# A change to a kernel

A Trainium2 kernel in Tile. Each change is traced through the code before it is run; then its result is given, and at the end why.

## The inputs

From the reference program:

~~~python
D_MODEL = 1024
BATCH = 1
SEQ = 256
DEPTH = 1
SB_WIDTH = D_MODEL // 2
SB_HEAD_DIM = 64
SB_HEADS = SB_WIDTH // SB_HEAD_DIM
SB_BLOCK = 128
HGRN_WIDTH = D_MODEL // 2
HGRN_HEAD_DIM = 128
HGRN_HEADS = HGRN_WIDTH // HGRN_HEAD_DIM
HGRN_CHUNK = 64
N_EXPERTS = 32
TOP_K = 4
D_FF = D_MODEL
SWIGLU_ALPHA = 1.702
SWIGLU_LIMIT = 7.0
EXPERT_BLOCK = 128
DEEPNORM_ALPHA = (2 * DEPTH) ** 0.25
DEEPNORM_BETA = (8 * DEPTH) ** -0.25
LN_EPS = 1e-5
RMS_EPS = 1e-6
IN_SPLITS = (SB_WIDTH, SB_WIDTH, SB_WIDTH, HGRN_WIDTH, HGRN_WIDTH, HGRN_WIDTH, HGRN_WIDTH, D_MODEL, D_MODEL)
IN_WIDTH = sum(IN_SPLITS)
GRID_W = 64
HEAD_DIM = 64
NA_HEADS = D_MODEL // 256
NA_WIDTH = NA_HEADS * HEAD_DIM
NA_KR_MAX = 8
NA_KC = 16
MLA_HEADS = D_MODEL // 128
MLA_NOPE = 64
MLA_ROPE = 32
MLA_V = 64
MLA_Q_RANK = 384
MLA_KV_RANK = 256
MLA_WIDTH = MLA_HEADS * MLA_V
ROPE_THETA = 10000.0
Q_BLOCK = 128
CONV_WIDTH = D_MODEL // 4
CONV_K = 3
D_MIX = NA_WIDTH + MLA_WIDTH + CONV_WIDTH
EPS = 1e-6
def setup_inputs(seed=0):
    out = dict(first_inputs(seed))
    for name, value in second_inputs(seed + 1).items():
        if name != "x":
            out[name + "_2"] = value
    return out
def setup_inputs(seed=0):
    import zlib
    import numpy as np
    out = dict(_drawn_inputs(seed))
    spreads = {}
    factors = {'hgrn_lb_logits': 8.0,
     'hgrn_norm_g': 6.514,
     'router_b': 6.779,
     'expert_b_up': 8.0,
     'expert_b_down': 8.0,
     'norm1_g_2': 3.602,
     'norm2_g_2': 3.8,
     'na_q_g_2': 8.0,
     'na_k_g_2': 8.0,
     'na_rpb_2': 8.0,
     'mla_q_a_g_2': 8.0,
     'mla_kv_a_g_2': 4.115,
     'mla_qn_g_2': 8.0,
     'mla_kn_g_2': 8.0,
     'mla_qr_g_2': 8.0,
     'mla_kr_g_2': 8.0,
     'conv_b_2': 64.0,
     'out_norm_g_2': 3.978}
    for name, (base, spread) in spreads.items():
        noise = np.random.default_rng([zlib.crc32(name.encode()), seed]).standard_normal(out[name].shape)
        drawn = base * np.exp(spread * noise) if base else spread * noise
        out[name] = __import__('jax').numpy.asarray(drawn.astype(out[name].dtype))
    for name, factor in factors.items():
        out[name] = (out[name] * factor).astype(out[name].dtype)
    return out
~~~

## The kernel

This version passes the check below. Parts that the changes do not touch are left out, as marked.

~~~python
import math
from contextlib import ExitStack, contextmanager
import numpy as np
import concourse.bass as bass
import concourse.tile as tile
from concourse import mybir
from concourse._compat import with_exitstack
F32 = mybir.dt.float32
F32R = mybir.dt.float32r
I32 = mybir.dt.int32
AF = mybir.ActivationFunctionType
OP = mybir.AluOpType
PSUM = bass.MemoryType.PSUM
P = 128
T = 256
D = 1024
# ... lines 17 to 21 left out
NE = 32
CAP = 64
def _const_blocks():
    i = np.arange(P)
    s, t = i[:, None], i[None, :]
    b = {}
    b["ident"] = (s == t)
    b["slt"] = (s < t)
    b["negtri"] = -1.0 * (s >= t)
    b["cap"] = np.where(s < t, 3.0e38, -BIG)
    levels, smask = [], []
    for l in range(NL):
        same = (s >> l) == (t >> l)
        levels.append(same & np.where((t >> l) & 1, s <= t, s > t))
        smask.append(((t >> l) == (s >> l) + 1) & (((s >> l) & 1) == 0))
    g = (s >> 6) == (t >> 6)
    b["grp"] = g / 64.0
    n96 = np.arange(96)[None, :]
    w64 = np.arange(64)[None, :]
    c0 = np.clip((s & 63) - 8, 0, 48)
    ok = (w64 >= c0) & (w64 < c0 + 16)
    b["naok"] = ok
# ... lines 44 to 49 stand in the diff
    for k, v in b.items():
        v = np.asarray(v, np.float32)
        out.append(v)
        at[k] = (off, v.shape[1])
        off += v.shape[1]
    return np.ascontiguousarray(np.concatenate(out, 1)), at
CONSTS, CAT = _const_blocks()
NSMALL = CAT["smask"][0]
_COLS = [("hng", 4), ("c", 8), ("n1g", 8), ("n2g", 8), ("naq", 1), ("nak", 1), ("qag", 3), ("kvag", 2), ("qcat", 1),
         ("kcat", 1), ("convw", 6), ("convb", 2), ("ong", 8), ("bada", 48), ("l1g", 8), ("l1b", 8), ("l2g", 8), ("l2b", 8)]
# ... lines 60 to 64 left out
def pack_cols(I):
    def c(a):
        return np.ascontiguousarray(np.asarray(a).reshape(-1, P).T)
    def rows(*parts):
        v = np.concatenate([np.asarray(p).reshape(-1) for p in parts])
        return np.concatenate([v, np.zeros(P - v.size, v.dtype)]).reshape(P, 1)
    nq, nk = np.asarray(I["na_q_g_2"])[0], np.asarray(I["na_k_g_2"])[0]
    cols = [c(I["hgrn_norm_g"]), c(I["c_2"]), c(I["norm1_g_2"]), c(I["norm2_g_2"]), rows(nq, nq), rows(nk, nk),
            c(I["mla_q_a_g_2"]), c(I["mla_kv_a_g_2"]), rows(I["mla_qn_g_2"], np.ones(32, np.float32)),
            rows(I["mla_kn_g_2"], np.ones(32, np.float32)), c(I["conv_w_2"]), c(I["conv_b_2"]), c(I["out_norm_g_2"]),
# ... lines 75 to 80 stand in the diff
    i = np.arange(64)
    dc = np.clip(i[None, :] - i[:, None] + 15, 0, 30)
    return np.ascontiguousarray(np.asarray(rpb)[0][:, 4:11][:, :, dc].transpose(2, 0, 1, 3))
class Env:
    pass
def rsqrt(nc, dst, ms, eps, t, scale=1.0):
    nc.vector.tensor_scalar(t, ms, scale, eps, op0=OP.mult, op1=OP.add)
    nc.scalar.activation(dst, t, AF.Ln)
    last = nc.scalar.activation(dst, dst, AF.Exp, scale=-0.5)
# ... lines 90 to 92 left out
def split(nc, pool, src, tag, hi_eng="act", lo_eng="dve"):
    hi = pool.tile(list(src.shape), F32R, name=tag + "h")
    lo = pool.tile(list(src.shape), F32R, name=tag + "l")
    split_into(nc, hi, lo, src, hi_eng, lo_eng)
    return hi, lo
def split_into(nc, hi, lo, src, hi_eng="act", lo_eng="dve"):
    if hi_eng == "act":
        nc.scalar.activation(hi, src, AF.Copy)
# ... lines 101 to 105 left out
    e.tensor_tensor(lo, src, hi, op=OP.subtract)
# ... lines 107 to 111 left out
def after(tc, *insts):
    with ExitStack() as ctx:
        for i in insts:
            ctx.enter_context(tc.issue_after(i.ins))
        yield
def setup(ctx, tc, A):
    nc = tc.nc
    E = Env()
    E.nc, E.tc = nc, tc
    E.w2, E.turn = None, 0
    E.w = ctx.enter_context(tc.tile_pool(name="w", bufs=NW))
    E.c = ctx.enter_context(tc.tile_pool(name="c", bufs=1))
    nc.scalar.preload_act_table_set("natural_log_exp_and_others")
    E.ident = E.c.tile([P, P], F32, name="ident")
    nc.sync.dma_start(E.ident, A["consts"][:, 0:P])
    E.cols = E.c.tile([P, NCOL], F32, name="cols")
    nc.sync.dma_start(E.cols, A["cols"])
    return E
def colv(E, name, i=0, n=1, r=slice(None)):
    o = COL[name][0] + i
    return E.cols[r, o:o + n]
def unit(E, src):
    nc = E.nc
    if E.w2 is not None:
        i = E.turn % (NW + NW2)
        E.turn += 1
        pool, name = (E.w2, "u2") if i < NW2 else (E.w, "u")
    else:
        pool, name = E.w, "u"
    u = pool.tile(list(src.shape), F32, name=name)
    nc.sync.dma_start(u, src)
    return u
class Weights:
    def __init__(self, E, pool, srcs):
        self.E, self.pool, self.srcs, self.at, self.done, self.units = E, pool, srcs, 0, [], []
    def load(self, n):
        while len(self.units) < min(n, len(self.srcs)):
            self.units.append(unit(self.E, self.srcs[len(self.units)].rearrange("(k p) c -> p k c", p=P)))
    def ahead(self, n, lo_eng="dve"):
        self.load(n)
        while len(self.done) < min(n, len(self.srcs)):
            u = self.units[len(self.done)]
            self.done.append(self.split(u, u.shape[1], (u.shape[1] + 1) // 2, lo_eng))
# ... lines 155 to 157 left out
    def __call__(self, src):
        i = self.at
        assert str(src) == str(self.srcs[i])
        self.at += 1
# ... lines 162 to 165 left out
    E.nc.sync.dma_start(t, bass.AP(tensor=src.tensor, offset=src.offset, ap=[[0, P], [1, n]]))
    return t
class LayerNorm:
    def __init__(self, E, tm):
        self.E, self.tm = E, tm
        self.st = tm.tile([P, 2, 4, 6], F32, name="lnst", bufs=1)
# ... lines 172 to 175 left out
        nc, tm = self.E.nc, self.tm
# ... lines 177 to 185 left out
    def normal(self, h, a, c):
        return self.E.nc.vector.tensor_scalar(h[:, a, c], h[:, a, c], self.mu[:, a:a + 1], self.rs[:, a:a + 1],
                                       op0=OP.subtract, op1=OP.mult)
def phase_a(E, A, open_h1, experts):
    nc, tc = E.nc, E.tc
    with ExitStack() as ctx:
        al = ctx.enter_context(tc.tile_pool(name="al", bufs=1))
        sp2 = ctx.enter_context(tc.tile_pool(name="asp", bufs=4))
        tm = ctx.enter_context(tc.tile_pool(name="atm", bufs=2))
        pp = ctx.enter_context(tc.tile_pool(name="aps", bufs=2, space=PSUM))
# ... lines 196 to 270 left out
        ps = pp.tile([P, 4, P], F32, name="one")
# ... lines 272 to 302 left out
            e = tm.tile([P, 2, T], F32, name="sg")
# ... lines 304 to 312 left out
            e = tm.tile([P, 2, T], F32, name="sg")
# ... lines 314 to 395 left out
        def st_l(hp):
# ... lines 397 to 402 left out
            for b in (0, 256):
                nc.vector.tensor_tensor(z[:, :, b:b + P], z[:, :, b:b + P],
                                        K["cap"][:, None, :].to_broadcast([P, 2, P]), op=OP.min)
            nc.scalar.activation(s_, z[:, :, :384], AF.Exp)
        def st_v(hp):
            u = S[hp]
            po = pp.tile([P, 512], F32, name="one")
            for hh in range(2):
                h = 2 * hp + hh
                r = slice(hh * 64, hh * 64 + 64)
                nc.tensor.matmul(po[r, :T], sv[:, 0, h * 64:h * 64 + 64], u[:, hh, 0:256], start=True, stop=False)
                nc.tensor.matmul(po[r, P:T], sv[:, 1, h * 64:h * 64 + 64], u[:, hh, 256:384], start=False, stop=True)
            split_into(nc, osh[:, hp], osl[:, hp], po[:, :T])
        M = Modulation(E, A, ((0, 2048),), lambda n: tm.tile([P, 512], F32, name=n, tag="sg"))
# ... lines 417 to 419 left out
        levf = unit(E, A["consts"][:, CAT["lev"][0]:])
# ... lines 421 to 430 left out
        nc.scalar.activation(skT[:, 0:2], proj_t(SK), AF.Copy)
# ... lines 432 to 434 left out
        nc.scalar.activation(skT[:, 2:4], proj_t(SK + 256), AF.Copy)
# ... lines 436 to 440 left out
        nc.scalar.activation(sqT[:, 0:2], proj_t(SQ), AF.Copy, scale=0.125)
# ... lines 442 to 444 left out
        nc.scalar.activation(sqT[:, 2:4], proj_t(SQ + 256), AF.Copy, scale=0.125)
# ... lines 446 to 456 left out
        def gate_g(i, ps):
            e = tm.tile([P, 2, T], F32, name="sg")
# ... lines 459 to 474 left out
        wsplit.load(wsplit.at + 4)
        ectx.close()
        h1 = open_h1()
        al2 = ctx.enter_context(tc.tile_pool(name="al2", bufs=1))
        def mod_step(n=1):
            for _ in range(n):
# ... lines 481 to 487 left out
        def branch(name, oh, ol, i):
            w = wsplit(name[:, i * 512:(i + 1) * 512])
            pss = [pp.tile([P, 2, T], F32, name="pj") for _ in range(2)]
            for j in range(4):
                for k in range(4):
                    mm3(nc, pss[j // 2][:, j % 2], w(k, slice(j * P, (j + 1) * P)), (oh[:, k], ol[:, k]),
# ... lines 494 to 502 left out
        for i in range(2):
            ee = []
            for jj in range(2):
                e = tm.tile([P, 2, T], F32, name="sg")
                sigm(e, proj_t(GH + (2 * i + jj) * 256))
                ee.append(e)
# ... lines 509 to 511 left out
                nc.sync.dma_start(x, xsrc)
                ln = LayerNorm(E, E.c)
            for jj, ps in enumerate(branch(hgw, ogh, ogl, i)):
                c = slice(i * 4 + 2 * jj, i * 4 + 2 * jj + 2)
                nc.vector.tensor_tensor(ee[jj], ps, ee[jj], op=OP.mult)
# ... lines 517 to 523 stand in the diff
        def h_turn(i):
            ps = pp.tile([P, 2, T], F32, name="one")
            for j in range(2):
                for a in range(2):
                    nc.tensor.transpose(ps[:, j, a * P:(a + 1) * P], h1[:, a, (2 * i + j) * P:(2 * i + j + 1) * P],
                                        E.ident)
            hTs[i] = tm.tile([P, 2, T], F32, name="hTr", tag="sg")
            nc.scalar.activation(hTs[i], ps, AF.Copy)
# ... lines 532 to 536 left out
        for i in range(4):
            cs = slice(i * 256, (i + 1) * 256)
            w = wsplit(wo[:, cs])
            if i == 3:
                X.load_up(0)
                X.load_up(1, NW + NW2 - 8)
# ... lines 543 to 551 left out
            if i == 3:
                M.turn(pp, "one")
# ... lines 554 to 560 left out
        lt = tm.tile([P, T], F32, name="lt", tag="sg")
        nc.scalar.activation(lt, pl, AF.Copy)
        ps = pp.tile([P, 2, NE], F32, name="pj")
        for a in range(2):
            nc.tensor.matmul(ps[:, a], lt[:, a * P:(a + 1) * P], X.fold, start=(a == 0), stop=(a == 1))
        ln.scales()
        X.logits(ps, ln)
# ... lines 568 to 574 stand in the diff
        self.rw = pool.tile([P, 8, NE], F32, name="rw")
        nc.sync.dma_start(self.rw, A["router_w"][0].rearrange("(k p) e -> p k e", p=P))
        self.rb = row_bcast(E, pool, A["router_b"], NE, "rb")
# ... lines 578 to 585 stand in the diff
        nc.gpsimd.memset(rc[:, P:], 1.0)
        self.slt, self.ones = rc[:, :P], rc[:, P:]
        self.it = pool.tile([P, CAP], F32, name="it")
        nc.gpsimd.iota(self.it, pattern=[[1, CAP]], base=0, channel_multiplier=0, allow_small_or_imprecise_dtypes=True)
        self.scan = pool.tile([P, 2, NE], F32, name="scan")
        nc.gpsimd.memset(self.scan, 1.0)
        nc.gpsimd.memset(self.scan[:, :, 0:1], 0.0)
        self.fold = pool.tile([P, NE], F32, name="fold")
        nc.vector.tensor_reduce(self.fold, E.ident.rearrange("p (g e) -> p e g", g=4), op=OP.add,
                                axis=mybir.AxisListType.X)
    def fold_ln(self, pp, tag):
        nc, E = self.E.nc, self.E
        nc.vector.tensor_tensor(self.grw, self.rw, colv(E, "l1g", 0, 8)[:, :, None].to_broadcast([P, 8, NE]),
                                op=OP.mult)
        ps = pp.tile([P, 2, NE], F32, name=tag)
        for k in range(8):
            nc.tensor.matmul(ps[:, 0], self.ones, self.grw[:, k], start=(k == 0), stop=False)
        for k in range(8):
            nc.tensor.matmul(ps[:, 1], colv(E, "l1b", k).to_broadcast([P, P]), self.rw[:, k], start=False,
# ... lines 605 to 607 left out
    def logits(self, z, ln):
        nc = self.E.nc
        for a in range(2):
            d = self.lg[:, a]
            nc.vector.scalar_tensor_tensor(d, self.cr[:, 0], ln.mu[:, a:a + 1], z[:, a], op0=OP.mult, op1=OP.subtract)
            nc.vector.scalar_tensor_tensor(d, d, ln.nrs[:, a:a + 1], self.cr[:, 1], op0=OP.mult, op1=OP.add)
    def load_up(self, e, n=8):
        u = self.up_u.setdefault(e, [])
        while len(u) < n:
# ... lines 617 to 624 stand in the diff
    m8 = rp.tile([P, 2, 8], F32, name="m8")
    for a in range(2):
        nc.vector.max(m8[:, a], lg[:, a])
    def bc(t):
        return t.to_broadcast([P, 2, NE])
    gt = rp.tile([P, 2, NE], F32, name="gt")
    eq = rp.tile([P, 2, NE], F32, name="eq")
    cur = rp.tile([P, 2, NE], F32, name="cur")
    cnt = rp.tile([P, 2, 1], F32, name="cnt")
    nc.vector.tensor_tensor(gt, lg, bc(m8[:, :, 3:4]), op=OP.is_gt)
    nc.vector.tensor_tensor(eq, lg, bc(m8[:, :, 3:4]), op=OP.is_equal)
    nc.vector.tensor_reduce(cnt, gt, op=OP.add, axis=mybir.AxisListType.X)
    flat = lambda t: t.rearrange("p a e -> p (a e)")
    nc.vector.tensor_tensor_scan(flat(cur), flat(X.scan), flat(eq), 0.0, op0=OP.mult, op1=OP.add)
    sel = rp.tile([P, 2, NE], F32, name="sel")
    nc.vector.tensor_tensor(cur, cur, bc(cnt), op=OP.add)
    nc.vector.tensor_scalar(cur, cur, 4.0, None, op0=OP.is_le)
    nc.vector.tensor_tensor(eq, eq, cur, op=OP.mult)
# ... lines 643 to 649 stand in the diff
    nc.tensor.matmul(tot, X.ones, sel[:, 0], start=True, stop=False)
    nc.tensor.matmul(tot, X.ones, sel[:, 1], start=False, stop=True)
    nc.vector.tensor_tensor(gates, lg, bc(m8[:, :, 0:1]), op=OP.subtract)
    gexp = nc.scalar.activation(gates, gates, AF.Exp)
    def counted():
        nc.vector.scalar_tensor_tensor(pos, ps, 1.0, sel, op0=OP.add, op1=OP.mult)
        nc.vector.tensor_scalar(pos, pos, -1.0, None, op0=OP.add)
    def rest():
        nc.vector.tensor_tensor(gates, gates, sel, op=OP.mult)
# ... lines 659 to 667 stand in the diff
        nc.vector.scalar_tensor_tensor(over, pos, float(CAP), gates, op0=OP.is_ge, op1=OP.mult)
    return gexp, selected, counted, rest
def phase_b(E, A, X, acc):
    nc, tc = E.nc, E.tc
    up_u, dn_u, bup, it = X.up_u, X.dn_u, X.bup, X.it
    with ExitStack() as ctx:
        b1 = ctx.enter_context(tc.tile_pool(name="b1", bufs=1))
        pp = ctx.enter_context(tc.tile_pool(name="bps", bufs=1, space=PSUM))
        R = Env()
        R.hh = hh = b1.tile([P, 2, D], F32R, name="hh")
# ... lines 678 to 684 stand in the diff
        lnb = row_bcast(E, rp, A["ln1_b"], D, "lnb")
        bdn = b1.tile([NE, D], F32, name="bdn")
        nc.sync.dma_start(bdn, A["expert_b_down"][0])
        loaded = load_late(E, A, b1)
        gexp, selected, counted, rest = route(E, X, rp, pp, R)
        parts = [(a, slice(i * 512, (i + 1) * 512)) for i in range(2) for a in range(2)]
        for a, c in parts:
            last = nc.scalar.activation(hh[:, a, c], acc[:, a, c], AF.Identity, bias=X.ln.shift[:, a:a + 1],
                                        scale=X.ln.rs[:, a:a + 1])
        def normal(behind, i):
            with after(tc, behind):
                return X.ln.normal(acc, *parts[i])
        def low(behind, i):
            a, c = parts[i]
            with after(tc, behind):
                return nc.vector.tensor_tensor(hl[:, a, c], acc[:, a, c], hh[:, a, c], op=OP.subtract)
# ... lines 701 to 705 left out
        def scale_acc():
            for t in (lng, lnb):
                nc.scalar.activation(t, t, AF.Copy, scale=ALPHA)
            for a in range(2):
                e = nc.vector if a == 0 else nc.gpsimd
                e.tensor_tensor(acc[:, a], acc[:, a], lng, op=OP.mult)
                e.tensor_tensor(acc[:, a], acc[:, a], lnb, op=OP.add)
        def late():
            with after(tc, *sw_last, last_dg[0]):
                prep_c(E, b1, loaded)
                prep_sin(E)
                prep_bias(E, loaded)
        def b_down():
            gT = b1.tile([NE, T], F32, name="gT")
            ps = pp.tile([P, 2, P], F32, name="t")
            for a in range(2):
                nc.tensor.transpose(ps[:NE, a], gates[:, a], E.ident)
# ... lines 723 to 847 stand in the diff
    s = tm.tile(shape, F32, name="sws" + n, bufs=1)
    l = tm.tile(shape, F32, name="swl" + n, bufs=1)
    act = tm.tile(shape, F32, name="act" + n)
    sl = (slice(None),) * (len(shape) - 1)
    nc.vector.tensor_scalar(g, ps[sl + (slice(0, None, 2),)], 7.0, None, op0=OP.min)
    sg = nc.scalar.activation(s, g, AF.Sigmoid, scale=1.702)
    nc.vector.tensor_scalar(l, ps[sl + (slice(1, None, 2),)], 7.0, -7.0, op0=OP.min, op1=OP.max)
    nc.vector.scalar_tensor_tensor(l, l, 1.0, g, op0=OP.add, op1=OP.mult)
    sw_last[:] = [sg, nc.vector.tensor_mul(act, l, s)]
    return act
# ... lines 858 to 866 stand in the diff
    with ExitStack() as ctx:
        tm = ctx.enter_context(tc.tile_pool(name="otm", bufs=1))
        with tc.If(nc.values_load(R.flag[0:1, 0:1], min_val=0, max_val=1) > 0):
            idr = tm.tile([P, P], F32R, name="idr")
            nc.scalar.activation(idr, E.ident, AF.Copy)
            for k in range(8):
                ps = pp.tile([P, 2, T], F32, name="g")
                for a in range(2):
                    for n, part in enumerate((R.hh, R.hl)):
                        nc.tensor.matmul(ps[:, 0, a * P:(a + 1) * P], part[:, a, k * P:(k + 1) * P], idr,
                                         start=(a + n == 0), stop=(a + n == 2))
                nc.scalar.activation(hT[:, k], ps[:, 0], AF.Identity, bias=colv(E, "l1b", k), scale=colv(E, "l1g", k))
            with tc.For_i(0, NE, 1) as e:
                nc.vector.tensor_scalar(at, at, 1.0, None, op0=OP.add)
                for a in range(2):
                    w8 = tm.tile([P, NE], F32, name="w8")
                    nc.vector.tensor_scalar(w8, it, at, None, op0=OP.is_equal)
                    nc.vector.tensor_mul(w8, w8, over[:, a])
                    wt = tm.tile([P, 1], F32, name="wt")
                    nc.vector.tensor_reduce(wt, w8, op=OP.add, axis=mybir.AxisListType.X)
                    aT = tm.tile([P, 8, P], F32, name="oaT")
                    for b in range(2):
                        for j in range(2):
                            br = tm.tile([1, 512], F32, name="br")
                            nc.sync.dma_start(br, bup[bass.ds(e, 1), (2 * b + j) * 512:(2 * b + j + 1) * 512])
                            nc.tensor.matmul(ups[:, j], ones[0:1], br, start=True, stop=False)
                        for k in range(8):
                            u = tm.tile([P, D], F32, name="ou")
                            nc.sync.dma_start(u, wup[bass.ds(e, 1), k * P:(k + 1) * P, b * D:(b + 1) * D]
                                              .rearrange("o p c -> (o p) c"))
# ... lines 897 to 908 stand in the diff
                        for j in range(2):
                            nc.tensor.matmul(ys[j], aT[:, c], u[:, j * 512:(j + 1) * 512], start=(c == 0), stop=(c == 7))
                    for j in range(2):
                        d = acc[:, a, j * 512:(j + 1) * 512]
                        nc.vector.scalar_tensor_tensor(d, ys[j], wt, d, op0=OP.mult, op1=OP.add)
def load_late(E, A, tmp):
    nc = E.nc
    o, w = CAT["grp"]
    E.grp = E.late.tile([P, w], F32, name="kgrp")
    nc.sync.dma_start(E.grp, A["consts"][:, o:o + w])
    inv = tmp.tile([P, 16], F32, name="inv")
    o = CAT["inv"][0]
    nc.sync.dma_start(inv, A["consts"][:, o:o + 16])
    gr = tmp.tile([P, 2, 32], F32, name="ropeg")
    nc.sync.dma_start(gr, bass.AP(tensor=A["ropeg"].tensor, offset=A["ropeg"].offset, ap=[[0, P], [32, 2], [1, 32]]))
    pos = tmp.tile([P, 2], I32, name="posi")
    nc.sync.dma_start(pos, A["positions_2"][0].rearrange("(a p) -> p a", p=P))
    ok = tmp.tile([P, 128], F32, name="naok")
    o = CAT["naok"][0]
    nc.sync.dma_start(ok, A["consts"][:, o:o + 128])
    E.bias = E.late.tile([P, 2, 4, T], F32, name="nabias")
    z = A["rpbx"]
    for r in range(4):
        src = bass.AP(tensor=z.tensor, offset=z.offset + (3 - r) * 64, ap=[[28 * 64, 64], [7 * 64, 4], [1, T]])
        h = (r % 2) * 64
        nc.sync.dma_start(E.bias[h:h + 64, r // 2], src)
    return inv, gr, pos, ok
def prep_c(E, tmp, loaded):
    nc = E.nc
    inv, gr, pos, ok = loaded
    pf = tmp.tile([P, 2], F32, name="posf")
    nc.vector.tensor_copy(pf, pos)
    ang = tmp.tile([P, 2, 16], F32, name="ang")
    for a in range(2):
        nc.vector.tensor_scalar(ang[:, a], inv, pf[:, a:a + 1], None, op0=OP.mult)
    t = tmp.tile([P, 2, 16], F32, name="angt")
    E.cs = E.late.tile([P, 2, 2, 16], F32, name="cossin")
    magic = 1.5 * 2.0 ** 23
    c1 = 6.28125
    c2 = np.float32(2 * math.pi - c1)
    c2 = float((c2.view(np.uint32) & np.uint32(0xFFFFF000)).view(np.float32))
# ... lines 950 to 961 left out
    E.ropeC = E.late.tile([P, 2, 2, 32], F32, name="ropeC")
    E.ropeS = E.late.tile([P, 2, 2, 32], F32, name="ropeS")
# ... lines 964 to 978 left out
def prep_mod(E, A):
    nc = E.nc
    E.mod = E.c.tile([P, 48], F32, name="mod")
    E.cact = E.c.tile([P, 8], F32, name="cact")
    e = E.c.tile([P, 8], F32, name="cacte")
    cv = colv(E, "c", 0, 8)
    nc.scalar.activation(e, cv, AF.Exp, scale=-1.0)
    nc.vector.tensor_scalar(e, e, 2.0 ** 62, None, op0=OP.min)
    nc.scalar.activation(e, e, AF.Ln, bias=1.0)
    nc.scalar.activation(e, e, AF.Exp, scale=-1.0)
    nc.vector.tensor_mul(E.cact, cv, e)
    E.one = E.c.tile([P, 1], F32, name="one1")
    nc.vector.memset(E.one, 1.0)
def prep_bias(E, loaded):
    ok = loaded[3]
    for a in range(2):
        b = E.bias[:, a].rearrange("p h (j w) -> p (h j) w", j=4)
        for i, op in ((0, OP.mult), (1, OP.add)):
            E.nc.gpsimd.tensor_tensor(b, b, ok[:, None, i * 64:(i + 1) * 64].to_broadcast([P, 16, 64]), op=op)
class Modulation:
    def __init__(self, E, A, parts, rows):
        self.E, self.w, self.rows = E, A["w_ada_2"][0], rows
        self.todo = [(c, n, k) for c, n in parts for k in range(0, 8, 2048 // n)]
    def load(self):
        self.at, self.n, self.k = c, n, k = self.todo.pop(0)
        m = 2048 // n
        u = unit(self.E, self.w[k * P:(k + m) * P, c:c + n].rearrange("(k p) c -> p k c", p=P))
        return [(k + i, u[:, i]) for i in range(m)]
    def step_sum(self, pool):
        nc, E = self.E.nc, self.E
        if not self.todo:
            return
        for k, u in self.load():
            if k == 0:
                self.acc = pool.tile([P, self.n], F32, name="moda")
                nc.scalar.activation(self.acc, u, AF.Copy, scale=E.cact[:, 0:1])
            else:
                nc.scalar.activation(u, u, AF.Copy, scale=E.cact[:, k:k + 1])
                nc.gpsimd.tensor_tensor(self.acc, self.acc, u, op=OP.add)
    def finish_sum(self, pp, tag):
        nc, E, n = self.E.nc, self.E, self.n // 4
        ps = pp.tile([P, 512], F32, name=tag)
        for i in range(4):
            nc.tensor.matmul(ps[32 * i:32 * i + 1, :n], E.one, self.acc[:, i * n:(i + 1) * n], start=True, stop=True)
        self.take(ps)
    def step_mm(self, pm, pp, tag, **kw):
        nc, E = self.E.nc, self.E
# ... lines 1026 to 1045 left out
    def turn(self, pp, tag, **kw):
        nc, E, c, n = self.E.nc, self.E, self.at // P, self.n // P
        ps = pp.tile([P, 4, P], F32, name=tag, **kw)
        m = n // 4
        for b in range(m):
            nc.tensor.transpose(ps[:, b], self.row[:, b * P:(b + 1) * P], E.ident)
        v = lambda t: t.rearrange("p (i b) -> p i b", b=m)
        nc.vector.tensor_tensor(v(E.mod[:, c:c + n]), ps[:, :m, 0:128:32].rearrange("p b i -> p i b"),
                                v(colv(E, "bada", c, n)), op=OP.add)
def phase_c(E, A, x1, out):
    nc, tc = E.nc, E.tc
    with ExitStack() as ctx:
# ... lines 1058 to 1079 left out
        with ExitStack() as ctx2:
            c2 = ctx2.enter_context(tc.tile_pool(name="c2", bufs=1))
            tm = ctx2.enter_context(tc.tile_pool(name="ctm", bufs=2))
# ... lines 1083 to 1166 left out
            raw = c2.tile([P, 2, 768], F32, name="raw")
# ... lines 1168 to 1174 left out
            X = mybir.AxisListType.X
# ... lines 1176 to 1195 left out
            def c_norm():
                ss = tm.tile([P, 3, 2, 3], F32, name="css", bufs=1)
                parts = ((0, 384), (384, 640), (640, 672))
                for i, (c0, c1_) in enumerate(parts):
                    for a in range(2):
                        sq = tm.tile([P, 2, T], F32, name="gsq", bufs=3)
                        n = c1_ - c0
                        nc.scalar.activation(sq.rearrange("p a b -> p (a b)")[:, :n], raw[:, a, c0:c1_], AF.Square,
                                             scale=n ** -0.5, accum_out=ss[:, 0, a, i:i + 1])
# ... lines 1205 to 1314 left out
            def score(i):
                ps = pp.tile([P, 2, T], F32, name="s", bufs=2)
                if i < 4:
# ... lines 1318 to 1322 left out
                    scale = 1.0
                else:
# ... lines 1325 to 1327 left out
                    s, scale = ps, 96.0 ** -0.5
# ... lines 1329 to 1340 left out
            def turn(i):
                pt = pp.tile([P, 2, T], F32, name="t")
                for b in range(2):
                    for a in range(2):
                        nc.tensor.transpose(pt[:, b, a * P:(a + 1) * P], PR[i][:, a, b * P:(b + 1) * P], E.ident)
                pT = tm.tile([P, 2, T], F32, name="pT")
                nc.scalar.activation(pT, pt, AF.Copy)
                PV[i] = pT
# ... lines 1349 to 1387 left out
            def filled(i, at):
                if (i, at) in fill:
                    fill[i, at]()
            score(0)
            score(1)
            for i in range(12):
# ... lines 1394 to 1396 left out
                turn(i)
# ... lines 1398 to 1430 left out
        with ExitStack() as ctx2:
            c3 = ctx2.enter_context(tc.tile_pool(name="c3", bufs=1))
            tm = ctx2.enter_context(tc.tile_pool(name="dtm", bufs=2))
            ah = c3.tile([P, 22, T], F32R, name="ah")
            al = c3.tile([P, 22, T], F32R, name="al")
            with tc.tile_pool(name="dps", bufs=2, space=PSUM) as pp:
                for i in range(11):
                    pss = []
                    for base in (0, FF):
# ... lines 1440 to 1445 left out
                        pss.append(ps)
                    s = tm.tile([P, 2, T], F32, name="sg")
# ... lines 1448 to 1450 left out
            with tc.tile_pool(name="eps", bufs=1, space=PSUM) as pp:
# ... lines 1452 to 1458 left out
                def outputs(c):
                    for a in range(2):
                        ps = pp.tile([P, 4, P], F32, name="t", bufs=2)
                        for j in range(4):
                            nc.tensor.transpose(ps[:, j], x1T[:, c + j, a * P:(a + 1) * P], E.ident)
                        d = o[:, a, c * P:(c + 4) * P]
                        if a == 0:
                            nc.scalar.activation(d, ps.rearrange("p a b -> p (a b)"), AF.Copy)
# ... lines 1467 to 1469 left out
                for i in range(10):
                    w_down(wsplit(wd[i * 256:(i + 1) * 256, :]), i, range(8))
                    if i == 0:
                        g2.turn(pp, "t", bufs=2)
# ... lines 1474 to 1485 left out
_INS = ["x", "w_in", "hgrn_lb_logits", "w_branch_sb", "w_branch_hgrn", "w_out", "ln1_g", "ln1_b", "router_w",
        "router_b", "expert_w_up", "expert_b_up", "expert_w_down", "expert_b_down", "ln2_g", "ln2_b", "positions_2",
        "w_ada_2", "w_in_2", "mla_w_uq_2", "mla_w_ukv_2", "w_out_2", "w_gu_2", "w_down_2"]
@with_exitstack
def kernel_body(ctx, tc, A, out):
    nc = tc.nc
    E = setup(ctx, tc, A)
    prep_mod(E, A)
    wctx = ExitStack()
    X = []
    def open_h1():
        acc = ctx.enter_context(tc.tile_pool(name="h1p", bufs=1, side="right")).tile([P, 2, D], F32, name="acc")
# ... lines 1498 to 1504 stand in the diff
    E.w2 = None
    with tc.issue_after(sw_last[0].ins):
        nc.scalar.preload_act_table_set("natural_log_exp_and_others")
    phase_c(E, A, acc, out)
def kernel(**inputs):
    import concourse.bacc as bacc
    from concourse.bass_utils import run_bass_kernel_spmd
    nc = bacc.Bacc("TRN2", target_bir_lowering=False, num_devices=1)
    given = {n: np.ascontiguousarray(inputs[n]) for n in _INS}
# ... lines 1514 to 1519 stand in the diff
        arrays[f"in_{name}_dram"] = a
        A[name] = nc.dram_tensor(f"in_{name}_dram", a.shape, mybir.dt.from_np(a.dtype), kind="ExternalInput").ap()
    out = nc.dram_tensor("out_0_dram", (1, T, D), F32, kind="ExternalOutput").ap()
    with tile.TileContext(nc) as tc:
        kernel_body(tc, A, out)
    r = run_bass_kernel_spmd(nc, [arrays], core_ids=[0])
    return r.results[0]["out_0_dram"]
~~~

## The check

Each version is built for the chip and then run in the instruction-level simulator with its race detector on. The run must end, and the outputs must be finite and agree with the reference within bounds. A version can fail by a data race, a semaphore race, a deadlock, NaN or inf, wrong values, a read of memory that it has not written, or a refusal by the build. The simulator fills memory that was never written with NaN and refuses most reads of bytes that still belong to an earlier tile. Tile gives a tile its slot at its first write; tiles of one tag take their slots in the order in which the code first writes them, while other ready work may be reordered; a deadlock over slots is found when the kernel is built. The race detector takes semaphore waits and drains, with what follows from them, as order. Queue order serves between TensorE's matmuls and transposes, except in the row-tile case below; on another engine it does not order a compute instruction's write after an earlier compute instruction's read, whatever the distance. It also counts as data races, when nothing orders them, two engines on one PSUM bank and 32-partition quadrant, reads included; two matmuls from different row tiles of one tiling mode into one bank and quadrant; and two Pool instructions in which different Q7 cores both read or both write the same 16 partitions, the cores being counted from each operand's start partition. A wait on an engine's compute instruction covers its earlier compute instructions. Most reads of SBUF or PSUM bytes last written under another tensor's name are refused, padding included.

## Change 1, to the kernel above

~~~diff
--- before.py
+++ after.py
@@ -44,6 +44,8 @@
     b["nabig"] = np.where(ok, 0.0, -BIG)
     inv = (10000.0 ** (-np.arange(16) / 16.0)).astype(np.float32)
     b["inv"] = np.broadcast_to(inv, (P, 16))
+    ie = np.arange(2 * NE)[None, :]
+    b["bsel"] = ((s >> 6) == ie // NE) & (s % NE == ie % NE)
     b["smask"] = np.concatenate(smask + [s == t], 1)
     b["lev"] = np.concatenate(levels + [s > t, s <= t], 1)
     out, at, off = [], {}, 0
@@ -75,6 +77,9 @@
             c(I["b_ada_2"]), c(I["ln1_g"]), c(I["ln1_b"]),
             c(I["ln2_g"]), c(I["ln2_b"])]
     return np.ascontiguousarray(np.concatenate(cols, 1))
+def pack_bup(I):
+    b = np.asarray(I["expert_b_up"])[0].reshape(NE, 2, 2, 512).transpose(2, 0, 1, 3).reshape(2, 1, NE, 1024)
+    return np.ascontiguousarray(np.broadcast_to(b, (2, 2, NE, 1024)).reshape(P, 1024))
 def pack_rope(I):
     return np.ascontiguousarray(np.concatenate([np.asarray(I["mla_qr_g_2"]), np.asarray(I["mla_kr_g_2"])], 0))
 def spread_rpb(rpb):
@@ -517,7 +522,7 @@
                 nc.vector.tensor_add(gs[:, c], gs[:, c], ee[jj])
                 split_into(nc, meh[:, c], mel[:, c], gs[:, c])
         mod_step(8)
-        X = experts()
+        X = experts(tm)
         pl = pp.tile([P, T], F32, name="big")
         X.fold_ln(pp, "one")
         hTs = {}
@@ -568,7 +573,7 @@
         X.ln = ln
         return h1, X
 class Experts:
-    def __init__(self, E, A, pool):
+    def __init__(self, E, A, pool, tmp):
         nc = E.nc
         self.E, self.A, self.wup, self.wdn = E, A, A["expert_w_up"][0], A["expert_w_down"][0]
         self.up_u, self.dn_u = {}, {}
@@ -578,8 +583,19 @@
         self.lg = pool.tile([P, 2, NE], F32, name="lg")
         self.cr = pool.tile([P, 2, NE], F32, name="cr")
         self.grw = pool.tile([P, 8, NE], F32, name="grw")
-        self.bup = pool.tile([NE, 2048], F32, name="bup")
-        nc.sync.dma_start(self.bup, A["expert_b_up"][0])
+        self.bup = pool.tile([P, 1024], F32R, name="bup")
+        for i in range(2):
+            raw = tmp.tile([P, 512], F32, name="braw", tag="sg")
+            c = slice(i * 512, (i + 1) * 512)
+            nc.sync.dma_start(raw, A["bupx"][:, c])
+            nc.scalar.activation(self.bup[:, c], raw, AF.Copy)
+            for r in (slice(32, 64), slice(96, 128)):
+                nc.vector.tensor_tensor(self.bup[r, c], raw[r], self.bup[r, c], op=OP.subtract)
+        self.sel = pool.tile([P, 2, NE], F32R, name="bsel")
+        raw = tmp.tile([P, 2, NE], F32, name="sraw", tag="sg")
+        o, w = CAT["bsel"]
+        nc.sync.dma_start(raw, A["consts"][:, o:o + w].rearrange("p (i e) -> p i e", i=2))
+        nc.scalar.activation(self.sel, raw, AF.Copy)
         rc = pool.tile([P, 2 * P], F32, name="rc")
         o = CAT["slt"][0]
         nc.sync.dma_start(rc[:, :P], A["consts"][:, o:o + P])
@@ -617,8 +633,10 @@
             k = len(u)
             u.append(unit(self.E, self.wup[e, k * P:(k + 1) * P, :]))
     def load_dn(self, e):
-        self.dn_u[e] = [unit(self.E, self.wdn[e, c * 2 * P:(c + 1) * 2 * P, :].rearrange("(c p) d -> p c d", p=P))
-                        for c in range(4)]
+        for c in range(4):
+            for i in range(2):
+                self.dn_u[e + i, c] = unit(self.E, self.wdn[e + i, c * 2 * P:(c + 1) * 2 * P, :]
+                                           .rearrange("(p s) d -> p s d", s=2))
 def route(E, X, rp, pp, R):
     nc, tc = E.nc, E.tc
     lg = X.lg
@@ -643,7 +661,7 @@
     selected = nc.vector.tensor_tensor(sel, gt, eq, op=OP.add)
     gates, pos = R.gates, R.pos
     ps = pp.tile([P, 2, NE], F32, name="t")
-    tot = pp.tile([P, NE], F32, name="y")
+    tot = pp.tile([P, NE], F32, name="y", bufs=2)
     nc.tensor.matmul(ps[:, 0], X.slt, sel[:, 0], start=True, stop=False)
     nc.tensor.matmul(ps[:, 1], X.ones, sel[:, 0], start=False, stop=False)
     nc.tensor.matmul(ps[:, 1], X.slt, sel[:, 1], start=False, stop=True)
@@ -659,9 +677,9 @@
         nc.vector.tensor_reduce(cnt, gates, op=OP.add, axis=mybir.AxisListType.X)
         nc.vector.reciprocal(cnt, cnt)
         nc.vector.tensor_tensor(gates, gates, bc(cnt), op=OP.mult)
-        R.over = over = rp.tile([P, 2, NE], F32, name="over")
+        over = R.over
         mc = rp.tile([P, 1], F32, name="mc")
-        R.flag = flag = rp.tile([P, 1], I32, name="flag")
+        flag = R.flag
         nc.vector.tensor_reduce(mc, tot, op=OP.max, axis=mybir.AxisListType.X)
         nc.vector.tensor_scalar(mc, mc, float(CAP), None, op0=OP.is_gt)
         nc.vector.tensor_copy(flag, mc)
@@ -678,7 +696,10 @@
         R.hl = hl = b1.tile([P, 2, D], F32R, name="hl")
         R.gates = gates = b1.tile([P, 2, NE], F32, name="gates")
         R.pos = pos = b1.tile([P, 2, NE], F32, name="pos")
+        R.over = b1.tile([P, 2, NE], F32, name="over")
+        R.flag = b1.tile([P, 1], I32, name="flag")
         tx = ctx.enter_context(tc.tile_pool(name="btx", bufs=2))
+        tm = ctx.enter_context(tc.tile_pool(name="btm", bufs=2))
         octx = ExitStack()
         rp = octx.enter_context(tc.tile_pool(name="brt", bufs=1))
         lng = row_bcast(E, rp, A["ln1_g"], D, "lng")
@@ -723,125 +744,147 @@
             nc.scalar.activation(gT, ps[:NE], AF.Copy)
             for a in range(2):
                 for i in range(2):
-                    ps = pp.tile([P, 512], F32, name="c")
+                    ps = pp.tile([P, 512], F32, name="y", bufs=2)
                     nc.tensor.matmul(ps, gT[:, a * P:(a + 1) * P], bdn[:, i * 512:(i + 1) * 512], start=True,
                                      stop=True)
                     c = slice(i * 512, (i + 1) * 512)
                     nc.vector.tensor_tensor(acc[:, a, c], acc[:, a, c], ps, op=OP.add)
         Dm, xgs, Gs, last_dg = {}, {}, {}, []
-        def prep_x(g, then=lambda k: None):
+        def prep_d(g):
             dm = tx.tile([P, 2, 4, CAP], F32R, name="dm")
             es = slice(4 * g, 4 * g + 4)
             for a in range(2):
                 done = nc.vector.tensor_tensor(dm[:, a], it[:, None, :].to_broadcast([P, 4, CAP]),
-                                        pos[:, a, es, None].to_broadcast([P, 4, CAP]), op=OP.is_equal)
+                                               pos[:, a, es, None].to_broadcast([P, 4, CAP]), op=OP.is_equal)
             if g == 0:
                 done = low(normal(low(normal(low(done, 1), 2), 2), 3), 3)
                 with after(tc, done):
                     rest()
-            dg = tx.tile([P, 2, 4, 2, CAP], F32, name="dg", bufs=1)
+            dg = tx.tile([P, 2, 4, CAP], F32, name="dg", bufs=1)
             for a in range(2):
-                for i in range(2):
-                    last_dg[:] = [nc.gpsimd.tensor_tensor(dg[:, a, :, i], dm[:, a].bitcast(F32),
-                                            gates[:, a, es, None].to_broadcast([P, 4, CAP]), op=OP.mult)]
-            xg = tx.tile([P, 8, T], F32, name="xg")
-            xgs[g], Dm[g] = xg, dg
-            for c in range(0, 8, 2):
-                ps = pp.tile([P, 2, T], F32, name="g" if g else "gtcy"[c // 2])
-                n = 0
-                for j in range(2):
-                    cs_ = slice((c + j) * P, (c + j + 1) * P)
-                    for a in range(2):
-                        for part in (hh, hl):
-                            nc.tensor.matmul(ps[:, j], part[:, a, cs_], dm[:, a].rearrange("p e s -> p (e s)"),
-                                             start=(n == 0), stop=(n == 7))
-                            n += 1
-                for j in range(2):
-                    g_, b_ = colv(E, "l1g", c + j), colv(E, "l1b", c + j)
-                    if j == 0:
-                        nc.scalar.activation(xg[:, c + j], ps[:, j], AF.Identity, bias=b_, scale=g_)
-                    else:
-                        nc.vector.tensor_scalar(xg[:, c + j], ps[:, j], g_, b_, op0=OP.mult, op1=OP.add)
-                if c:
-                    then(c - 2)
-                    then(c - 1)
-            then(6)
-            then(7)
+                last_dg[:] = [nc.gpsimd.tensor_tensor(dg[:, a], dm[:, a].bitcast(F32),
+                                                      gates[:, a, es, None].to_broadcast([P, 4, CAP]), op=OP.mult)]
+            xgs[g], Dm[g] = tx.tile([P, 8, T], F32, name="xg"), (dm, dg)
+        def prep_x(g, c, name="g"):
+            xg, dm = xgs[g], Dm[g][0]
+            ps = pp.tile([P, 2, T], F32, name=name, bufs=2 if name == "y" else 1)
+            n = 0
+            for j in range(2):
+                cs_ = slice((c + j) * P, (c + j + 1) * P)
+                for a in range(2):
+                    for part in (hh, hl):
+                        nc.tensor.matmul(ps[:, j], part[:, a, cs_], dm[:, a].rearrange("p e s -> p (e s)"),
+                                         start=(n == 0), stop=(n == 7))
+                        n += 1
+            for j in range(2):
+                g_, b_ = colv(E, "l1g", c + j), colv(E, "l1b", c + j)
+                if j == 0:
+                    nc.scalar.activation(xg[:, c + j], ps[:, j], AF.Identity, bias=b_, scale=g_)
+                else:
+                    nc.vector.tensor_scalar(xg[:, c + j], ps[:, j], g_, b_, op0=OP.mult, op1=OP.add)
         def prep_g(g):
-            dg = Dm[g]
-            for e in range(2):
-                ps = pp.tile([P, 2, T], F32, name="t")
-                for ee in range(2):
-                    for a in range(2):
-                        nc.tensor.transpose(ps[:, ee, a * P:(a + 1) * P],
-                                            dg[:, a, 2 * e + ee].rearrange("p i s -> p (i s)"), E.ident)
-                G = tm.tile([P, 2, T], F32, name="G", bufs=4)
-                nc.scalar.activation(G, ps, AF.Copy)
-                Gs[4 * g + 2 * e], Gs[4 * g + 2 * e + 1] = G[:, 0], G[:, 1]
-        acts = {}
-        def up(e, ks=range(8)):
+            dg = Dm[g][1]
+            ps = pp.tile([P, 2, T], F32, name="t")
+            for q in range(2):
+                for a in range(2):
+                    nc.tensor.transpose(ps[:, q, a * P:(a + 1) * P],
+                                        dg[:, a, 2 * q:2 * q + 2].rearrange("p e s -> p (e s)"), E.ident)
+            G = tm.tile([P, 2, T], F32, name="G")
+            nc.scalar.activation(G, ps, AF.Copy)
+            Gs[2 * g], Gs[2 * g + 1] = G[:, 0], G[:, 1]
+        acts, aTs = {}, {}
+        def up(e, at=None):
             sl = slice((e % 4) * CAP, (e % 4 + 1) * CAP)
             ps = pp.tile([P, 2, 512], F32, name="up", bufs=2)
-            sel_e = E.ident[0:NE, e:e + 1].to_broadcast([NE, CAP])
+            sel_e = tx.tile([P, P], F32R, name="sel")
+            nc.gpsimd.tensor_copy(sel_e.rearrange("p (i s) -> p i s", i=2),
+                                  X.sel[:, :, e:e + 1].to_broadcast([P, 2, CAP]))
             for b in range(2):
-                for i in range(2):
-                    c = slice(b * 1024 + i * 512, b * 1024 + (i + 1) * 512)
-                    nc.tensor.matmul(ps[i * 64:(i + 1) * 64, b], sel_e, bup[:, c], start=True, stop=False)
+                nc.tensor.matmul(ps[:, b], sel_e, bup[:, b * 512:(b + 1) * 512], start=True, stop=False)
             def step(k):
                 for b in range(2):
                     for i in range(2):
                         c = slice(b * 1024 + i * 512, b * 1024 + (i + 1) * 512)
                         nc.tensor.matmul(ps[i * 64:(i + 1) * 64, b], xgs[e // 4][:, k, sl], up_u[e][k][:, c],
                                          start=False, stop=(k == 7))
-            if not ks:
+                for f in (at or {}).get(k, ()):
+                    f()
+            if at is None:
                 return ps, step
-            for k in ks:
+            for k in range(8):
                 step(k)
-            return ps
-        def dn(e):
-            act = acts.pop(e)
+            acts[e] = swiglu(nc, tm, ps, [P, 2, 256])
+        def turn(e):
+            act = acts.pop(e).rearrange("q b (p s) -> q b s p", s=2)
             ps = pp.tile([P, 4, P], F32, name="t")
             for b in range(2):
-                for j in range(2):
-                    nc.tensor.transpose(ps[:, 2 * b + j], act[:, b, j * P:(j + 1) * P], E.ident)
-            aT = tm.tile([P, 4, P], F32, name="aT")
+                for s in range(2):
+                    nc.tensor.transpose(ps[:, 2 * b + s], act[:, b, s], E.ident)
+            aTs[e] = aT = tm.tile([P, 4, P], F32, name="aT", bufs=3)
             nc.scalar.activation(aT, ps, AF.Copy)
-            y = pp.tile([P, 512], F32, name="y")
-            for c in range(8):
-                b, i, j = c // 4, (c // 2) % 2, c % 2
-                for oh in range(2):
-                    nc.tensor.matmul(y[oh * 64:(oh + 1) * 64], aT[:, 2 * b + j, i * 64:(i + 1) * 64],
-                                     dn_u[e][c // 2][:, c % 2, oh * 512:(oh + 1) * 512], start=(c == 0), stop=(c == 7))
-            ys = tm.tile([P, 512], F32, name="ys")
-            nc.scalar.activation(ys, y, AF.Copy)
-            for a in range(2):
-                for oh in range(2):
-                    r = slice(oh * 64, (oh + 1) * 64)
-                    pc = pp.tile([P, 512], F32, name="cg"[oh] if e < NE - 1 else "cgty"[2 * a + oh])
-                    nc.tensor.matmul(pc, Gs[e][r, a * P:(a + 1) * P], ys[r], start=True, stop=True)
-                    c = slice(oh * 512, (oh + 1) * 512)
-                    nc.vector.tensor_tensor(acc[:, a, c], acc[:, a, c], pc, op=OP.add)
+        def dn(e):
+            X.load_dn(e)
+            y = [pp.tile([P, 512], F32, name="y", bufs=2) for _ in range(2)]
+            for c in range(4):
+                for s in range(2):
+                    for oh in range(2):
+                        for i in range(2):
+                            nc.tensor.matmul(y[oh][i * 64:(i + 1) * 64],
+                                             aTs[e + i][:, 2 * (c // 2) + s, (c % 2) * 64:(c % 2 + 1) * 64],
+                                             dn_u[e + i, c][:, s, oh * 512:(oh + 1) * 512],
+                                             start=(c + s == 0), stop=(c + s == 4))
+            ys = tm.tile([P, 2, 512], F32, name="ys", bufs=1)
+            nc.scalar.activation(ys[:, 0], y[0], AF.Copy)
+            nc.vector.tensor_copy(ys[:, 1], y[1])
+            return ys
+        def combine(e, ys, a, names=("y", "y")):
+            for oh in range(2):
+                pc = pp.tile([P, 512], F32, name=names[oh], bufs=2 if names[oh] == "y" else 1)
+                nc.tensor.matmul(pc, Gs[e // 2][:, a * P:(a + 1) * P], ys[:, oh], start=True, stop=True)
+                c = slice(oh * 512, (oh + 1) * 512)
+                nc.vector.tensor_tensor(acc[:, a, c], acc[:, a, c], pc, op=OP.add)
+        ctx.enter_context(tc.manual_schedule(engines={mybir.EngineType.PE, mybir.EngineType.SP}))
         hT = tx.tile([P, 8, T], F32, name="xg")
-        ps, step = up(0, ())
-        prep_x(0, step)
+        prep_d(0)
+        ps, step = up(0)
+        for c in range(0, 8, 2):
+            prep_x(0, c, "gtyy"[c // 2])
+            if c:
+                step(c - 2)
+                step(c - 1)
+        step(6)
+        step(7)
         scale_acc()
-        overflow(E, A, X, rp, pp, R, acc, hT)
         octx.close()
-        tm = ctx.enter_context(tc.tile_pool(name="btm", bufs=2))
         acts[0] = swiglu(nc, tm, ps, [P, 2, 256])
-        prep_g(0)
+        X.load_up(1)
+        up(1, {3: [lambda: prep_g(0)], 6: [lambda: turn(0)]})
+        overflow(E, A, X, tm, pp, R, acc, hT)
+        X.load_up(2)
+        up(2, {3: [lambda: turn(1)]})
         b_down()
-        for e in range(1, NE + 1):
-            if e == 2:
-                late()
-            if e < NE:
-                X.load_up(e)
-                acts[e] = swiglu(nc, tm, up(e), [P, 2, 256])
-                if e % 4 == 1 and e // 4 + 1 < 8:
-                    prep_x(e // 4 + 1)
-                    prep_g(e // 4 + 1)
-            X.load_dn(e - 1)
-            dn(e - 1)
+        late()
+        for e in range(0, NE, 2):
+            ys = dn(e)
+            if e + 3 > NE:
+                break
+            at = {0: [lambda: combine(e, ys, 0)], 2: [lambda: combine(e, ys, 1)]}
+            if e % 4 == 0 and e + 4 < NE:
+                g = e // 4 + 1
+                prep_d(g)
+                for k, c in ((1, 0), (3, 2), (4, 4), (5, 6)):
+                    at.setdefault(k, []).append(lambda c=c: prep_x(g, c))
+                at[6] = [lambda: prep_g(g)]
+            X.load_up(e + 3)
+            up(e + 3, at)
+            if e + 4 < NE:
+                X.load_up(e + 4)
+                up(e + 4, {0: [lambda: turn(e + 2)], 3: [lambda: turn(e + 3)]})
+            else:
+                turn(e + 2)
+                turn(e + 3)
+        combine(NE - 2, ys, 0, "yy")
+        combine(NE - 2, ys, 1, "tg")
 sw_last = []
 def swiglu(nc, tm, ps, shape, n=""):
     g = tm.tile(shape, F32, name="swg" + n, bufs=1)
@@ -858,9 +901,9 @@
 def overflow(E, A, X, b1, pp, R, acc, hT):
     nc, tc = E.nc, E.tc
     wup, wdn, bup = A["expert_w_up"][0], A["expert_w_down"][0], A["expert_b_up"][0]
-    it = b1.tile([P, NE], F32, name="ite")
+    it = b1.tile([P, NE], F32, name="ite", bufs=1)
     nc.gpsimd.iota(it, pattern=[[1, NE]], base=0, channel_multiplier=0, allow_small_or_imprecise_dtypes=True)
-    at = b1.tile([P, 1], F32, name="at")
+    at = b1.tile([P, 1], F32, name="at", bufs=1)
     nc.gpsimd.memset(at, -1.0)
     over, ones = R.over, X.ones
     ups = pp.tile([P, 2, 512], F32, name="up", bufs=2)
@@ -897,12 +940,12 @@
                             for j in range(2):
                                 nc.tensor.matmul(ups[:, j], hT[:, k, a * P:(a + 1) * P], u[:, j * 512:(j + 1) * 512],
                                                  start=False, stop=(k == 7))
-                        act = swiglu(nc, tm, ups, [P, 2, 256], "o")
+                        act = swiglu(nc, b1, ups, [P, 2, 256])
                         ps = pp.tile([P, 4, P], F32, name="t")
                         for j in range(4):
                             nc.tensor.transpose(ps[:, j], act[:, j // 2, (j % 2) * P:(j % 2 + 1) * P], E.ident)
                         nc.scalar.activation(aT[:, 4 * b:4 * b + 4], ps, AF.Copy)
-                    ys = [pp.tile([P, 512], F32, name=n) for n in ("y", "c")]
+                    ys = [pp.tile([P, 512], F32, name="y", bufs=2) for _ in range(2)]
                     for c in range(8):
                         u = tm.tile([P, D], F32, name="ou")
                         nc.sync.dma_start(u, wdn[bass.ds(e, 1), c * P:(c + 1) * P, :].rearrange("o p c -> (o p) c"))
@@ -1498,7 +1541,7 @@
         X.append(wctx.enter_context(tc.tile_pool(name="bc", bufs=1, side="right")))
         E.w2 = wctx.enter_context(tc.tile_pool(name="w2", bufs=NW2, side="right"))
         return acc
-    acc, X = phase_a(E, A, open_h1, lambda: Experts(E, A, X[0]))
+    acc, X = phase_a(E, A, open_h1, lambda tmp: Experts(E, A, X[0], tmp))
     E.late = ctx.enter_context(tc.tile_pool(name="late", bufs=1))
     phase_b(E, A, X, acc)
     wctx.close()
@@ -1514,6 +1557,7 @@
     given["cols"] = pack_cols(inputs)
     given["rpbx"] = spread_rpb(inputs["na_rpb_2"])
     given["ropeg"] = pack_rope(inputs)
+    given["bupx"] = pack_bup(inputs)
     given["consts"] = CONSTS
     arrays, A = {}, {}
     for name, a in given.items():
~~~

### Trace

1. The diff, hunk by hunk.
- Constants: new block `bsel` [128, 64] before `smask`; later offsets move by 64.
- `pack_bup`: bias repacked to [128, 1024], passed as `bupx`.
- `experts(tm)`: `Experts` borrows `atm`, tag `sg`, for `braw` and `sraw`.
- `bup` becomes [P, 1024] F32R, high and low parts; new `sel` [P, 2, NE] F32R.
- `load_dn`: two experts, 8 units, rows as `(p s)`.
- `route`: `tot` on tag `y`, bufs=2; `over` and `flag` move to `b1`.
- `btm` opens before `brt`.
- `b_down`: tag `c` becomes `y`.
- `prep_x` splits into `prep_d` and `prep_x`; `dg` loses its doubled axis; `prep_g` packs two experts.
- `up`: F32R bias matmul through `sel_e`; hooks `at`.
- `dn` splits into `turn`, `dn`, `combine`.
- `manual_schedule` for PE and SP; new loop order.
- `overflow`: runs after `up(1)`, temporaries in `btm`, `ys` on `y`.

2. Does the bias land where `step` accumulates? `step` sends column `b*1024 + i*512 + c` to rows `i*64..`, bank b. `pack_bup` gives row `i*64 + dup*32 + e`, column `b*512 + c`. `sel_e[p, i*64+s]` is `bsel[p, i*32+e]`, one where `p>>6 == i` and `p%32 == e`. For e = 5, i = 1 that is rows 69 and 101: high part plus `raw - high`, written on rows 32:64 and 96:128. Both inputs of that subtract start at the same partition. The sum is the bias for half i. Each bank gets one `start=True` over 128 partitions, then `start=False`. The mapping agrees.

3. Are the new F32R operands legal? `bup` is written by ScalarE and VectorE, like `split_into`. `sel_e` is written by `nc.gpsimd.tensor_copy` from F32R `X.sel`, SBUF to SBUF, partitions 0..127 on both sides, so each core keeps its 16. Whether GpSimd may write float32r the Trainium skill does not say; the lines of `split_into` that pick other engines are left out. This stays a small refusal risk.

4. PSUM banks in `bps`: `t` 1, `g` 1, `y` 2, `up` 2 x 2 = 4. Total 8 of 8, tag `c` gone. `tot` holds one `y` slot until `rest()`, inside `prep_d(0)`, ahead of `prep_x(0, 4, "y")` and `prep_x(0, 6, "y")`. Both slots are free in time.

5. `turn` and `dn` indices. Column f of `act[:, b]`, rows half i, is hidden unit `b*512 + i*256 + f`, with f = 2p + s. Unit c holds row `c*256 + 2p + s` at `[p, s]`, so b = c//2, half = c%2. `dn` reads `aTs[..][:, 2*(c//2)+s, (c%2)*64:]`, which matches. `start=(c + s == 0)` fires once per bank and column half; expert i writes quadrants 2i and 2i+1 only, so the groups are independent. `stop=(c + s == 4)` holds only at c = 3, s = 1. `G[:, q]` has rows (expert of pair, slot), as `ys` has, and `Gs[e // 2]` for e = 6 is `Gs[3] = G[:, 1]` of group 1, experts 6 and 7. Correct.

6. Late-bound lambdas. `combine(e, ys, ..)` and `turn(e + 2)` run inside the same trip. Trip e = 28 runs `up(31)`, then `turn(30)`, `turn(31)`. Trip e = 30 breaks, and the two closing `combine` calls use its `ys`. Every expert is turned once: 0 and 1 in the prologue, e+2 and e+3 per trip.

7. `act` slots. Tag `act` in `btm` has bufs=2. Order of writes and frees:
- act0 written; `up(1)` runs `turn(0)` at k = 6; act1 written.
- `overflow` writes `act` with the same tag while act1 is live: one slot remains, and each overflow `act` is read by its own transposes. Closed.
- `up(2)` runs `turn(1)` at k = 3; act2 written.
- Trip e = 0: `up(3)` writes act3 beside act2. `up(4)` turns 2 and 3 before act4.
- Trip e = 2: act4 and act5 live, turned in `up(6)`.
Never more than two.

8. `aT`, bufs=3. `dn(e)` reads aT e and e+1 and precedes on PE the turns of e+2 and e+3, so at most two are held when a turn needs a slot.

9. `xg`, bufs=2. `hT` is first written inside `overflow`, after xg0. Group 1 is written in `up(3)`, after the `If` block ends and frees `hT`; xg0 is still live. Group 2 is written in `up(7)`, long after xg0's last read in `up(3)`. Expert 4 reads group 1 after all four `prep_x` hooks in `up(3)`. Two slots suffice. `G`, bufs=2: G(g+1) is written at k = 6 of `up(e+3)` while G(g) lives until trip e+2, and G(g-1) is already freed.

10. `ys` bufs=1 and `y` rotation. `dn(e)` takes both `y` slots; the copies free them; `combine` takes them in `up(e+3)`, before `dn(e+2)` on PE. ScalarE reads `y[0]` and VectorE `y[1]`, different banks. In `overflow` the two `y` tiles are taken with no other live. `swg`, `sws`, `swl` have bufs=1 and are consumed within `swiglu`.

11. Weight units under fixed PE and SP order. SP order is up1, up2, dn(0,1), up3, up4, dn(2,3), the order PE consumes them, with `dn` loads by c then i as the matmuls read. The preloaded units of expert 1 are held across nothing now, since `up(1)` precedes `overflow`. Loads of up2 are traced after the `If`. `NW` and `NW2` are left out; two consecutive units are needed at once, and rotation supplies them.

12. `sg` tag in phase A. `braw`, `braw`, `sraw` are each read at once by ScalarE and VectorE. What `mod_step` keeps live on `sg` is left out. `h_turn` already rotates on that tag next.

13. SBUF. `bc` shrinks by 4 KiB less 256 B. `dg` halves to 2 KiB; `sel` adds 1 KiB. `btm` holds G 4, act 4, aT 6, ys 4, three swiglu tiles 6 = 24 KiB plus small tiles. It is now open together with `brt` (`lng`, `lnb` 8 KiB) and later with `otm` (about 11 KiB without its swiglu tiles). Before, `btm` took 26 KiB alone, and `brt` with `otm` about 28 KiB. The peak grows by roughly 7 KiB against 4 to 5 KiB saved. The total cannot be formed from the printed lines.

14. Reads moved. `over` and `flag` are written in `rest()` before `overflow` and survive `octx.close()` in `b1`. `acc` is scaled by `scale_acc` before `overflow`, `b_down` and `combine` add. `late()` is queued behind the swiglu of expert 2 and `dg` of group 0, both traced earlier. The `dg` multiply reads and writes from partition 0. The `If` body sits inside `manual_schedule`; how the builder treats that is not printed.

15. Weighing. No printed line gives a race, a slot cycle or a wrong index. The open risks, in order, are a refusal for space or for the GpSimd float32r write, then a cycle under the fixed PE order. The riskiest new access is the overflow's use of tag `act` while act1 is live, closed by `bufs=2` of `btm` and `turn(0)` at k = 6 of `up(1)`. The forecast is a pass.

Verdict before the run: it passes the check (chance of passing: 66 in 100).

### Result

The version deadlocked.

~~~text
DeadlockException: Deadlock detected!
Tile dm_4514 (needed by I-4515, InstTensorTensor from kernel.py::757) is waiting for a slot of tag 'dm' (without tag= or offset=, a tile's tag is its name) of pool 'btx' (bufs=2); all of that tag's slots are held by dm_3586, dm_4050.
Tile sel_3735 (needed by I-3736, InstTensorCopy from kernel.py::800) is waiting for a slot of tag 'sel' (without tag= or offset=, a tile's tag is its name) of pool 'btx' (bufs=2); all of that tag's slots are held by sel_3411, sel_3610.
Tile dg_4053 (needed by I-4054, InstTensorTensor from kernel.py::765) is waiting for a slot of tag 'dg' (without tag= or offset=, a tile's tag is its name) of pool 'btx' (bufs=1); all of that tag's slots are held by dg_3589.
Tile act_3144 (needed by I-3033, BassTileConditionalBlock from kernel.py::912) is waiting for a slot of tag 'act' (without tag= or offset=, a tile's tag is its name) of pool 'btm' (bufs=2); only 1 of that tag's slots is held (by act_3005), but this control-flow block can't start until as many are free as its body uses.
If the tiles on a line above must be live at the same time, raise bufs= for their tag or give some of them another tag.
  line 1567, in kernel: with tile.TileContext(nc) as tc:
~~~

## Trying a fix

The deciding line is the last: the conditional block I-3033 needs `act_3144`, while `act_3005` holds one of the two `act` slots of `btm`. The body calls `swiglu` for `a` and `b`, four `act` tiles, and cannot start until both slots are free; step 7 counted one as enough. `act_3005` is expert 1's, written after `turn(0)` released expert 0's. Its reader, `turn(1)`, is a hook of `up(2)`, and the manual PE order puts that behind `overflow`. The change set this off by passing `btm` to the body's `swiglu` without the suffix "o". The `dm`, `sel` and `dg` lines are later work stalled behind PE. A repair must empty the tag before the block. Calling `turn(1)` before `overflow` does so without the SBUF that separate temporaries would cost.

~~~diff
--- before.py
+++ after.py
@@ -860,7 +860,8 @@
         X.load_up(1)
         up(1, {3: [lambda: prep_g(0)], 6: [lambda: turn(0)]})
+        turn(1)
         overflow(E, A, X, tm, pp, R, acc, hT)
         X.load_up(2)
-        up(2, {3: [lambda: turn(1)]})
+        up(2, {})
         b_down()
         late()
~~~

`turn(1)` now precedes the block on PE, so both `act` slots are free when it starts. `aT` then holds experts 0 and 1 of three slots, and the block does not use that tag. Its other shared tags are free or, for `xg`, have the one slot that `hT` needs. `up(2, {})` still runs all eight steps, because only `None` returns early. No space is added. A wrong value or race that the deadlock hid is the remaining risk. Chance of passing: 80 in 100.

The patched version passed the check.

The pass confirms that expert 1's `act` was what kept the block from starting; it does not show whether the `tc.If` body was entered, and the patched version was not run on a chip. The patch cures the fault. It gives up only the placement of `turn(1)` among the matmuls of `up(2)`; the shared tags, the later `overflow` and the rest of the change stay. The sentence above that a repair must empty the tag is too strict: another tag for the body's `act`, which the message offers, would also take `act_3005` out of the count, at a cost in SBUF.

## Why change 1 failed

The deciding rule comes from the message: a control-flow block starts only when as many slots are free as its body uses, so a release that the fixed PE order keeps behind the block comes too late.

Before the change, the body's `swiglu` tiles came from `otm` under the suffix "o", and `overflow` ran before expert 0's `swiglu`.

The exception arises in `tile.TileContext`, before `run_bass_kernel_spmd`.

On a chip. The build stops while the instructions are being ordered, so no program exists and nothing reaches a chip.

The trace in hindsight. Step 7 reached the place and closed it wrongly: "one slot remains, and each overflow `act` is read by its own transposes. Closed." It assumed, unchecked, that a `tc.If` body can rotate through one spare slot as straight-line code does. Its closing count, "Never more than two", fails at the block, which wants both slots while act1 holds one. Step 14 noted that the builder's handling of the `If` body was unknown, but did not reopen step 7.

Step 15 named this access as the riskiest, then called it closed by `bufs=2` of `btm` and `turn(0)`, which frees act0 only. Its sentence that no printed line gives a slot cycle was therefore false.

The two risks ranked first were not the reported failure. The patched version keeps the GpSimd float32r copy into `sel_e`, adds no space and builds. The bank count of 8 and the 24 KiB sum for `btm` recount correctly. Step 12 has a slip without effect: `sraw` is read by ScalarE alone.

To carry over. When a change makes the body of a control-flow block, such as a `tc.If`, allocate from a pool tag that code outside also uses, count every slot of that tag the body uses, and check that as many can be free before the block starts, through releases that the order does not keep behind it. An outside holder may stay where enough slots are left, as group 0's `xg` does beside `hT`.
